# A change to a kernel

A Trainium2 kernel in raw Bass. Each change is traced through the code before it is run; then its result is given, and at the end why.

## The inputs

From the reference program:

~~~python
D_MODEL = 1024
BATCH = 1
SEQ = 512
DEPTH = 2
N_MIXERS = 2
N_A_LAYERS = (DEPTH + 1) // 2
N_B_LAYERS = DEPTH // 2
DIL_CONFIGS = ((128, 1), (512, 4), (2048, 16))
N_GROUPS = len(DIL_CONFIGS)
A_HEADS = 8
A_HEAD_DIM = 128
A_WIDTH = A_HEADS * A_HEAD_DIM
A_QKV_COLS = 3 * N_GROUPS * A_WIDTH
B_HEADS = 8
Q_LORA = 256
KV_LORA = 128
NOPE_DIM = 128
ROPE_DIM = 64
V_DIM = 128
QK_DIM = NOPE_DIM + ROPE_DIM
B_IN_COLS = Q_LORA + KV_LORA + ROPE_DIM
D_FF = 4 * D_MODEL
ROPE_THETA = 10000.0
EPS = 1e-6
Q_BLOCK = 128
NEG_FILL = -1e30
POOL_WINDOWS = (2, 4, 8, 16)
N_POOL_GROUPS = 4
POOL_GROUP_DIM = D_MODEL // 16
POOL_WIDTH = N_POOL_GROUPS * POOL_GROUP_DIM
HEAD_DIM = 64
N_Q_HEADS = D_MODEL // 128
N_KV_HEADS = 2
GROUP = N_Q_HEADS // N_KV_HEADS
Q_WIDTH = N_Q_HEADS * HEAD_DIM
KV_WIDTH = N_KV_HEADS * HEAD_DIM
WINDOW = 128
ROT_DIM = HEAD_DIM // 4
ROPE_THETA_2 = 500000.0
CONV_WIDTH = D_MODEL // 4
CONV_K = 3
N_BRANCHES = 3
FFN_K = 3
ALPHA = (2 * DEPTH) ** 0.25
def setup_inputs(seed=0):
    out = dict(first_inputs(seed))
    for name, value in second_inputs(seed + 1).items():
        if name != "x":
            out[name + "_2"] = value
    return out
def setup_inputs(seed=0):
    import zlib
    import numpy as np
    out = dict(_drawn_inputs(seed))
    spreads = {}
    factors = {'a_q_gain': 6.308,
     'a_k_gain': 5.762,
     'b_q_a_gain': 8.0,
     'b_kv_a_gain': 2.864,
     'b_q_gain': 8.0,
     'b_k_gain': 8.0,
     'pool_scale_2': 2.824,
     'attn_sinks_2': 59.568}
    for name, (base, spread) in spreads.items():
        noise = np.random.default_rng([zlib.crc32(name.encode()), seed]).standard_normal(out[name].shape)
        drawn = base * np.exp(spread * noise) if base else spread * noise
        out[name] = __import__('jax').numpy.asarray(drawn.astype(out[name].dtype))
    for name, factor in factors.items():
        out[name] = (out[name] * factor).astype(out[name].dtype)
    return out
~~~

## The kernel

This version passes the check below. Parts that the changes do not touch are left out, as marked.

~~~python
from contextlib import ExitStack, contextmanager
import numpy as np
import concourse.bass as bass
from concourse import mybir
F32 = mybir.dt.float32
F32R = mybir.dt.float32r
BF16 = mybir.dt.bfloat16
I32 = mybir.dt.int32
ALU = mybir.AluOpType
ACT = mybir.ActivationFunctionType
AX_X = mybir.AxisListType.X
P = 128
S = 512
D = 1024
KT = D // P
# ... lines 16 to 20 left out
NSQ = 4
# ... lines 22 to 25 left out
UP_SETS = D_FF2 // P // 2
# ... lines 27 to 30 left out
H_SCALE = 64.0 ** -0.5
# ... lines 32 to 34 left out
C_IDENT, C_ONES, C_MEAN, C_ROT, C_HALF, C_SWAP = (P * n for n in range(6))
# ... lines 36 to 38 left out
P_MIX, P_FFN, P_AQK, P_BQA, P_BKVA = 0, 16, 32, 38, 40
# ... lines 40 to 44 left out
N_LPAR = L_TAPS + 3 * 4 * UP_SETS
L_MIX = N_LPAR
N_LALL = N_LPAR + 2 * P
A_PAIR = dict(slab=18, group=6, sq=12, qk=12)
# ... lines 49 to 56 left out
H_PARTS = ((0, 3), (3, 2), (5, 2), (7, 4))
H_TWIST = {3: 2, 5: 2, 7: 2}
H_STEPS = 16
HALVES = (slice(0, 256), slice(256, 512))
GATE_LEAD = 10
# ... lines 62 to 68 stand in the diff
class Pos:
    def __init__(self, n, terms=()):
        self.n, self.terms = n, tuple(terms)
    def __add__(self, k):
        return Pos(self.n + k, self.terms)
    def inside(self, per, i):
        return Pos(self.n, self.terms + ((per, i),)) if per else self
    def times(self, k):
        return Pos(self.n * k, [(per * k, i) for per, i in self.terms])
    def value(self, k=0):
        v = self.n + k
        for per, i in self.terms:
            v = i * per + v
        return v
    def mod(self, m):
        assert all(per % m == 0 for per, _ in self.terms), (m, self.n)
        return self.n % m
# ... lines 86 to 88 left out
class Counts:
    NAMES = ("slab", "group", "split", "sq", "qk", "att", "ts", "hl", "ln", "up", "pre", "tw")
    def __init__(self):
        self.at = {name: Pos(0) for name in self.NAMES}
    def take(self, name, k=1):
        at = self.at[name]
        self.at[name] = at + k
        return at
    @contextmanager
    def stage(self, **adds):
        start = dict(self.at)
# ... lines 100 to 105 left out
    def loop(self, eng, runs, adds):
        start = dict(self.at)
# ... lines 108 to 125 left out
def add_waits(eng, sem, pos, k=0):
    if pos.terms or pos.n + k > 0:
        eng.wait_ge(sem, pos.value(k))
def block_program(nc, n_slabs, x_in, weights, consts, tables, masks_a, swaps_a, gains, table_h, layer_in, posn, out):
    with ExitStack() as ctx:
        def sb(name, shape, dt=F32):
            return ctx.enter_context(nc.sbuf_tensor(name, shape, dt))
        def sem(name):
            return ctx.enter_context(nc.semaphore(name))
        XT = sb("XT", [P, KT, S])
        HH = sb("HH", [P, KT, S], F32R)
# ... lines 137 to 144 left out
        lpar = sb("lpar", [P, N_LALL])
# ... lines 146 to 152 left out
        def tiles(at, n=1):
# ... lines 154 to 159 left out
        mean_w, rot_w = cst[:, C_MEAN:C_MEAN + P], cst[:, C_ROT:C_ROT + P]
# ... lines 161 to 164 left out
        sq = tiles3(7, NSQ)
# ... lines 166 to 231 left out
        XT4 = XT[:, :, :].rearrange("p (n k) s -> p n k s", k=2)
# ... lines 233 to 254 left out
        rsH, dsq = tiles(37), tiles(38)
        sq8 = tuple(tiles(at) for at in (20, 21, 22, 23, 21, 13, 14, 15))
        t1H, t2H = tiles(40), tiles(41)
        ps = ctx.enter_context(nc.psum_tensor("ps", [P, 8, S], F32))
        psf = ps[:, :, :].rearrange("p b s -> p (b s)")
# ... lines 260 to 269 left out
        split_src, split_hi, split_done = sem("split_src"), sem("split_hi"), sem("split_done")
        sq_ready, sq_used = sem("sq_ready"), sem("sq_used")
        sq_low, qk_kept, ones_ready = sem("sq_low"), sem("qk_kept"), sem("ones_ready")
        ts_ready = sem("ts_ready")
# ... lines 274 to 294 left out
        gx_sum, gx_hi, gx_done = sem("gx_sum"), sem("gx_hi"), sem("gx_done")
        vt_ready, vt_turned = sem("vt_ready"), sem("vt_turned")
        h_ready = sem("h_ready")
        ln_half, ln_mean, ln_x, ln_tile = sem("ln_half"), sem("ln_mean"), sem("ln_x"), sem("ln_tile")
        ln_rest, ln_off, ln_ms, ln_dsq = sem("ln_rest"), sem("ln_off"), sem("ln_ms"), sem("ln_dsq")
# ... lines 300 to 306 stand in the diff
        tw_first, tw_copied = sem("tw_first"), sem("tw_copied")
        up_sum, up_hi, up_done = sem("up_sum"), sem("up_hi"), sem("up_done")
        up_tap, up_a, up_gate = sem("up_tap"), sem("up_a"), sem("up_gate")
        y_ready, silu_ready = sem("y_ready"), sem("silu_ready")
        block = ctx.enter_context(nc.Block())
        def held(eng, sem):
            eng.sem_inc(sem, 1)
        def bank(g, n):
            return ps[:, 4 * g.mod(2) + n, :]
# ... lines 316 to 321 stand in the diff
            return ps[:, h_bank(g, 4 + j % 2), h * w:(h + 1) * w]
        def h_turned(g, at, n):
            base = h_bank(g, 6) * S + at
            return psf[:, base:base + n]
        def h_out(g):
# ... lines 327 to 341 left out
        def m_scores(j):
            return ps[:, (0, 4, 1)[j % 3], :]
        def tw_bank(g, n):
            return ps[:, 4 * g.mod(2) + n, :].rearrange("p (n t) -> p n t", t=256)
# ... lines 346 to 360 left out
        def m_out(j):
            return ps[:, 3 + 4 * (j % 2), 0:P]
        def wait_set_free(eng, g):
            eng.wait_ge(acc_free[g.mod(2)], g.div(2).times(FREE).value(FREE))
        def wait_taken(eng, g, parts=FREE):
            eng.wait_ge(acc_free[g.mod(2)], g.div(2).times(FREE).value(FREE + parts))
# ... lines 367 to 369 left out
        def _(sp):
            def x_piece(n):
                sp.dma_start(XT[:, 2 * n:2 * n + 2, :], x_in[:, 2 * n:2 * n + 2, :]).then_inc(x_load[n], 16)
# ... lines 373 to 394 left out
            for a, b in pieces:
                done += b - a
                sp.wait_ge(x_final, done)
                sp.dma_start(out[:, a:b, :], XT[:, a:b, :]).then_inc(out_done, 16)
# ... lines 399 to 412 left out
        def _(act):
# ... lines 414 to 417 left out
            def high_part(s, w=SLAB):
                n = s.mod(SLOTS)
                act.wait_ge(w_load[n], s.div(SLOTS).times(16).value(16))
# ... lines 421 to 423 left out
            def less_high_part(s, w=SLAB):
                n = s.mod(SLOTS)
                at = 256 if twisted(s) else 0
                act_f(wl[:, n, at:w], raw[:, n, at:w], ACT.Identity, scale=-1.0).then_inc(w_hi, 1)
# ... lines 428 to 443 left out
            def write_high(dst, src, s):
                act.wait_ge(split_src, s.value(1))
                act_f(dst, src, ACT.Copy).then_inc(split_hi, 1)
            def first_norm(gain):
                n, s, second = c.take("sq", KT), c.take("split", KT), c.take("split", KT)
# ... lines 449 to 454 left out
                def square(t):
                    act_f(sq_first[:, t, :], XT[:, t, :], ACT.Square).then_inc(sq_ready, 1)
# ... lines 457 to 485 left out
                act_f(rs_first, rs_first, ACT.Exp, scale=-0.5).then_inc(ts_ready, 1)
# ... lines 487 to 507 left out
            def gained_high(gain, t):
                act_f(HH[:, t, :], XT[:, t, :], ACT.Identity, scale=par[:, gain + t:gain + t + 1]).then_inc(split_hi, 1)
            def enter_first(gain):
                g, n = c.at["group"] + (-2), c.at["sq"]
                for t in range(4):
# ... lines 513 to 515 left out
                    act_f(sq[:, t, :], XT[:, t, :], ACT.Square).then_inc(sq_ready, 1)
            def enter_second(gain):
# ... lines 518 to 525 left out
                for t in range(4, KT):
                    act_f(sq_late[t - 4], XT[:, t, :], ACT.Square).then_inc(sq_ready, 1)
            def enter_scale():
                g = c.at["group"]
                act.wait_ge(sq_used, c.at["sq"].value(0))
                act_f(rsn, bank(g, 0), ACT.Ln, scale=1.0 / D, bias=cst[:, C_EPS6:C_EPS6 + 1])
                act.drain()
                act_f(rsn, rsn, ACT.Exp, scale=-0.5).then_inc(ts_ready, 1)
                c.take("ts")
            def a_squares(n, tiles_in, first):
                for t in (first, first + 1):
                    add_waits(act, sq_used, n, t - 1)
                    act_f(sq[:, t, :], tiles_in(t), ACT.Square)
                    act_f(sq_hi[:, t % 2, :], tiles_in(t), ACT.Square).then_inc(sq_ready, 1)
# ... lines 540 to 551 left out
            def a_rms(g, n, q, first):
# ... lines 553 to 558 left out
                for t in (first, first + 1):
                    act_f(rs[:, t, :], rs[:, t, :], ACT.Exp, scale=-0.5).then_inc(rs_ready, 1)
# ... lines 561 to 574 left out
            def a_gaps(pair):
                act.wait_ge(ap_g, pair + 1)
                act_f(st_exp, st_gap, ACT.Exp).then_inc(ap_w, 1)
# ... lines 578 to 598 left out
            def a_pair(pair, before, second):
# ... lines 600 to 611 left out
                act_f(vA[:, :, :], ps[:, 4 * g.mod(2):4 * g.mod(2) + 4, :], ACT.Copy).then_inc(acc_free[g.mod(2)], FREE)
# ... lines 613 to 630 left out
            def twist_square(k, i, sp):
# ... lines 632 to 636 left out
                act_f(MH[:, 2 * i:2 * i + 2, :], tw_out, ACT.Square).then_inc(split_hi, 2)
# ... lines 638 to 649 left out
            def ffn(between, layer):
                s0, k0 = c.at["slab"], c.take("tw", 12).n
                def first_quarter():
                    for half in range(2):
                        g, last = set_of(4, *((enter_scale, 3) if half == 0 else ()))
                        s = c.take("split", 4)
                        for t in range(4):
# ... lines 657 to 662 left out
                            act_f(MH[:, 4 * half + t, :], relu[:, t % 2, :], ACT.Square).then_inc(split_hi, 1)
# ... lines 664 to 698 left out
            second = first_norm(P_MIX)
# ... lines 700 to 717 left out
            for t, width in enumerate((256, 128)):
# ... lines 719 to 722 left out
                act_f(rs[:, t, :], rs[:, t, :], ACT.Exp, scale=-0.5).then_inc(lat_rs, 1)
# ... lines 724 to 735 left out
            def m_gained(b, n, first, pair, gain):
                return act_f(m_in[pair % 2][:, first:first + n, :], ps[:, b:b + n, :], ACT.Identity,
                             scale=par[:, gain:gain + 1])
            def m_query_high(b, pair, h):
                act_f(q_hi[pair % 2][h], ps[:, b, :], ACT.Identity, scale=par[:, P_BQK:P_BQK + 1]).then_inc(mn_hi, 1)
            def m_key_high(b, pair, h):
                act_f(k_hi[pair % 2][h], ps[:, b, :], ACT.Copy).then_inc(mn_hi, 1)
            def m_values(b, pair):
                return act_f(vM2[pair % 2][:, :, :], ps[:, b:b + 2, :].rearrange("p b (t s) -> p (b t) s", s=256), ACT.Copy)
            def m_key_scale(b, pair):
# ... lines 746 to 751 left out
                act_f(dst, dst, ACT.Exp, scale=-0.5).then_inc(mp_rs, 1)
            def m_query_scale(b, pair):
# ... lines 754 to 759 left out
                act_f(dst, dst, ACT.Exp, scale=-0.5).then_inc(mp_rs, 1)
# ... lines 761 to 820 left out
            def m_copy(j):
                act.wait_ge(att_t, (a + j).value(1))
                act_f(pTM[:, j % 2, :], ps[:, 2, :], ACT.Copy).then_inc(att_c, 1)
            def m_exp(j):
                act.wait_ge(att_m, (a + j).value(1))
                act_f(smM[j % 3], smM[j % 3], ACT.Exp, scale=q_scale(j), bias=col[:, 2 + j % 2:3 + j % 2],
# ... lines 827 to 830 left out
            def m_exps(j):
# ... lines 832 to 837 left out
                for k, at in enumerate((2, 4, 6)):
# ... lines 839 to 846 left out
            def copy_high(s, first, g):
                for t in range(4):
                    wait_taken(act, g, t + 1)
                    act_f(HH[:, first + t, :], XT[:, first + t, :], ACT.Copy).then_inc(split_hi, 1)
# ... lines 851 to 854 left out
            act.wait_ge(ang_ready, 1)
            act_f(sinH, ang, ACT.Sin)
            act_f(cosH, red, ACT.Sin).then_inc(trig_ready, 1)
            def closing(nslab, beta, end=False):
# ... lines 859 to 865 stand in the diff
                    if t == 4 and not end:
                        high_parts(s + 1, nslab - 3)
                    if t == 7 and not end:
                        high_part(s + (nslab - 2))
# ... lines 870 to 874 left out
                        wait_taken(act, g, t - 3)
                    act_f(sq8[t], XT[:, t, :], ACT.Square).then_inc(sq_ready, 1)
                first, second = HALVES
                act.wait_ge(ln_last, ln.value(1))
# ... lines 879 to 898 stand in the diff
                    if t == 0 and not end:
                        act_f(HH[:, 0, second], XT[:, 0, second], ACT.Identity, bias=bias).then_inc(split_hi, 1)
                        less_high_part(s + (nslab - 2))
                        continue
                    if end:
                        act_f(XT[:, t, :], XT[:, t, :], ACT.Identity, bias=bias).then_inc(x_final, 1)
                        continue
                    act_f(HH[:, t, :], XT[:, t, :], ACT.Identity, bias=bias).then_inc(split_hi, 1)
# ... lines 907 to 940 left out
            def up_twisted(first, sets, more):
# ... lines 942 to 946 left out
                for i in range(2 * sets):
# ... lines 948 to 950 left out
                    for t in range(2):
                        tap = L_TAPS + 4 * (2 * UP_SETS + first + i // 2) + 2 * t + i % 2
                        act_f(up_y[:, t, :], up_out[:, t, :], ACT.Identity, scale=lpar[:, tap:tap + 1])\
# ... lines 954 to 1022 left out
            for layer in turns(c, DEPTH2, H_LAYER):
                hl = c.take("hl")
                g, last = set_of(4, done=2 if layer else 0)
                act.wait_ge(h_ready, hl.value(1))
                act.dma_start(lpar[:, :], layer_in[layer]).then_inc(layer_load, 16)
# ... lines 1028 to 1038 left out
                def values_out():
                    act.wait_ge(vt_turned, hl.value(1))
# ... lines 1041 to 1065 left out
                act.wait_ge(layer_load, hl.times(16).value(16))
                for t in range(2):
                    act.wait_ge(mix_done, hl.times(2).value(t + 1))
# ... lines 1069 to 1083 left out
                def exp_heads(j, a):
# ... lines 1085 to 1088 left out
                    for h in range(2):
                        op = act_f(smH[:, j % 3, h * w:(h + 1) * w], smH[:, j % 3, h * w:(h + 1) * w], ACT.Exp,
                                   scale=H_SCALE, bias=col[:, b + 16 + h:b + 17 + h],
# ... lines 1092 to 1098 left out
                def high(j):
                    act.wait_ge(att_o, (a + j).value(1))
                    at = slice((j % 4) * P, (j % 4 + 1) * P)
                    if j >= 4:
                        act.wait_ge(low_done, hl.times(H_STEPS).value(j - 3))
# ... lines 1104 to 1109 left out
                for i in range(H_STEPS + 3):
# ... lines 1111 to 1130 left out
                    for n, at in ((1, 5), (2, 10)):
                        if i == at:
                            act.wait_ge(w_load[(s + (SLOTS + n)).mod(SLOTS)], (s + (SLOTS + n)).div(SLOTS).times(16).value(16))
# ... lines 1134 to 1175 left out
        def _(pe):
            c = Counts()
            mm = nc.tensor.matmul
            def wait_low(s):
                slot, turns = s.mod(SLOTS), s.div(SLOTS)
                if slot >= FIRST_LOW:
                    pe.wait_ge(w_lo[slot], turns.times(16).value(16))
                elif turns.terms or turns.n:
                    pe.wait_ge(w_lo[slot], turns.times(16).value(0))
# ... lines 1185 to 1203 left out
            def features(nslab, xh, xl, ready, first=0, n_tiles=4, width=512, per_slab=2, between=None, at=1, inside=None,
                         high_ready=None, each_bank=False):
                n_k = nslab * per_slab
                def body(g, slot, k, kt):
                    if 0 < kt < 4 and high_ready is not None:
                        high_ready(1, kt)
                        for t in range(n_tiles):
                            at = k * width + t * P
                            for w in (wh, wl):
                                mm(bank(g, t), w[:, slot, at:at + P], xh[:, first + kt, :], start=False, stop=False,
                                   skip_group_check=True)
                        ready(kt)
                        for t in range(n_tiles):
                            at = k * width + t * P
                            op = mm(bank(g, t), wh[:, slot, at:at + P], xl[:, first + kt, :], start=False, stop=False,
                                    skip_group_check=True)
                        return op
                    if kt == 0 and high_ready is not None:
# ... lines 1222 to 1228 left out
                        for t in range(n_tiles):
                            mm(bank(g, t), wh[:, slot, t * P:(t + 1) * P], xl[:, first, :], start=False, stop=False,
                               skip_group_check=True)
                        return None
                    ready(kt)
                    for t in range(n_tiles):
                        if each_bank and kt == 0:
                            pe.wait_ge(acc_free[g.mod(2)], g.div(2).times(FREE).value(t + 1))
                        at = k * width + t * P
                        for w, x in ((wh, xh), (wh, xl), (wl, xh)):
                            op = mm(bank(g, t), w[:, slot, at:at + P], x[:, first + kt, :],
                                    start=(kt == 0 and w is wh and x is xh), stop=(kt == n_k - 1 and w is wl),
                                    skip_group_check=high_ready is not None)
# ... lines 1242 to 1261 left out
            def keep_clock(g, k):
                for _ in range(k):
                    mm(bank(g, 3), ones, cst[:, 0:S], start=True, stop=True)
# ... lines 1265 to 1273 left out
            def scale_read():
                pe.wait_ge(ts_ready, c.at["ts"].value(0))
# ... lines 1276 to 1518 left out
            mm(ps[:, 2, :], swap_w, m_in[0][:, 2, :], start=True, stop=True).then_inc(mp_turned, 1)
# ... lines 1520 to 1525 left out
            def m_score(j):
                pair, h, r = j // M_PER, j // 4 % 2, slice((j % 4) * P, (j % 4 + 1) * P)
# ... lines 1528 to 1545 left out
            def m_transpose(j):
# ... lines 1547 to 1549 left out
                for b in range(4):
                    op = nc.tensor.transpose(ps[:, 2, b * P:(b + 1) * P], smM[j % 3][:, b * P:(b + 1) * P], ident)
# ... lines 1552 to 1597 left out
            pe.wait_ge(mp_low, M_STEPS)
            features(4, MH, ML, nothing)
            features(4, MH, ML, nothing)
            ffn(1)
            c.take("split", KT)
# ... lines 1603 to 1609 stand in the diff
                    for k in range(2):
                        kt, at = 2 * j + k, k * 512 + t * P
                        for w, x in ((wh, xh), (wh, xl), (wl, xh)):
                            op = mm(bank(g, t), w[:, slot, at:at + P], x[:, kt, :],
                                    start=(kt == 0 and w is wh and x is xh), stop=(kt == n_k - 1 and w is wl))
                    return op
                wait_set_free(pe, g)
                for j in range(nslab - 2):
# ... lines 1618 to 1621 left out
                    if j == 0:
                        wait_set_free(pe, gl)
                        pe.wait_ge(ln_half, ln.value(1))
                        mm(bank(gl, 0), half_w, t1H, start=True, stop=True).then_inc(ln_mean, 1)
                for t in range(4):
# ... lines 1627 to 1629 left out
                        op = products(j, t)
                        if t == 3:
                            op.then_inc(w_used, 1)
                    if t < 3:
# ... lines 1634 to 1645 stand in the diff
                        .then_inc(ln_ms, 1)
                if end:
                    kept = (bank(g, 0), bank(g, 1), bank(g, 2), bank(g, 3), bank(gl, 3))
                    for dst, t in zip(kept, END_ORDER[3:]):
                        mm(dst, ident, XT[:, t, :], start=True, stop=False)
                    pe.wait_ge(off_ready, 1)
# ... lines 1652 to 1658 stand in the diff
                    if half == 0 and ln is not None:
                        pe.wait_ge(hi_half, ln.value(1))
                    else:
                        pe.wait_ge(split_hi, (s + kt).value(1))
                return wait
            def down_pair(ready):
                g, s = c.take("group", 2), c.take("slab", 4)
                for j in range(2):
                    for half in range(2):
# ... lines 1668 to 1671 left out
                        for k in range(2):
                            kt = 2 * j + k
                            ready(kt)
                            for t in range(4):
                                at = k * 512 + t * P
                                for w, x in ((wh, MH), (wh, ML), (wl, MH)):
                                    op = mm(bank(g + half, t), w[:, slot, at:at + P], x[:, kt, :],
                                            start=(kt == 0 and w is wh and x is MH), stop=(kt == 3 and w is wl),
                                            skip_group_check=True)
                        op.then_inc(w_used, 1)
            def up_part(first, sets, ready, high_ready=None):
                s = c.at["split"]
                n_twist = H_TWIST.get(first, 0)
                if n_twist:
                    at = c.at["tw"].n - 24
                    if at % (2 * H_SUMS) == 0:
                        pe.wait_ge(up_done, 4 * (at // (2 * H_SUMS)) + 4)
# ... lines 1689 to 1699 left out
                if first != H_PARTS[-1][0]:
                    features(sets, MH, ML, nothing)
            for layer in turns(c, DEPTH2, H_LAYER):
                hl = c.take("hl")
                entered = c.at["split"] + (-KT)
                features(4, HH, HL, split_ready(entered),
                         high_ready=high_of(entered, c.at["ln"] + (-1) if layer else None))
                def rotate(g, first, n, at=0):
                    for t in range(at, at + n):
                        pe.wait_ge(kq_ready, hl.times(5).value(first + t + 1))
                        mm(bank(g, t), rot_w, qh[:, (first + t + 4) % 5, :], start=True, stop=True).then_inc(rot_done, 1)
                def turn_values(g):
                    pe.wait_ge(vt_ready, hl.value(1))
# ... lines 1713 to 1727 left out
                a = c.take("att", H_STEPS)
# ... lines 1729 to 1740 left out
                def mix():
                    g = c.take("group")
                    wait_set_free(pe, g)
                    pe.wait_ge(layer_load, hl.times(16).value(16))
                    for t in range(2):
                        pe.wait_ge(pool_ready, hl.times(2).value(t + 1))
                        mm(bank(g, t), lpar[:, L_MIX + t * P:L_MIX + (t + 1) * P], pooled[:, t, :], start=True, stop=True)\
                            .then_inc(mix_done, 1)
                def score(j):
                    t, n = j // 4, j % 4
                    keys = slice(0, P) if n == 0 else slice((n - 1) * P, (n + 1) * P)
                    w = P if n == 0 else 2 * P
                    if j == 0:
                        pe.wait_ge(qh_done, hl.times(5).value(5))
                        pe.wait_ge(mix_taken, hl.times(2).value(2))
# ... lines 1756 to 1770 left out
                def output(j):
# ... lines 1772 to 1774 left out
                    if j > 0:
                        pe.wait_ge(att_out, hl.times(H_STEPS).value(j))
# ... lines 1777 to 1815 left out
        def _(dve):
            c = Counts()
            v = nc.vector
            def split(count, make, buf, dst, own=False):
                s = c.take("split", count)
                add_waits(dve, split_done, s, 0)
                for t in range(count + 1):
                    if t < count:
                        if t >= NHF:
                            dve.wait_ge(split_done, (s + t).value(1 - NHF))
                        make(t, buf[:, t % NHF, :]).then_inc(split_src, 1)
# ... lines 1827 to 1832 left out
            def a_lows(n, first):
                for t in (first, first + 1):
                    dve.wait_ge(sq_ready, (n + t).value(1))
                    v.tensor_tensor(sq_lo[:, t % 2, :], sq[:, t, :], sq_hi[:, t % 2, :], ALU.subtract).then_inc(sq_low, 1)
            def first_norm(gain):
                n, s, second = c.take("sq", KT), c.take("split", KT), c.at["split"]
                g = c.take("group") + 1
                c.take("pre")
                dve.sem_inc(split_src, KT)
# ... lines 1842 to 1868 left out
                dve.wait_ge(ts_ready, c.take("ts").value(1))
                scaled = lambda first: lambda t, tile: v.scalar_tensor_tensor(
# ... lines 1871 to 1892 left out
            def enter_second(gain):
                s, n = c.take("split", KT), c.take("sq", KT)
                c.take("pre", 2)
                dve.sem_inc(split_src, KT)
# ... lines 1897 to 1904 left out
                v.tensor_tensor(sq[:, 0, :], sq[:, 0, :], sq_late[0], ALU.add).then_inc(pre_ready, 1)
            def scale_ready():
                dve.wait_ge(ts_ready, c.take("ts").value(1))
# ... lines 1908 to 2031 left out
            def twist_raw(k, s):
                n = s.mod(SLOTS)
                for m in range(2):
                    dve.wait_ge(w_load[n + m], s.div(SLOTS).times(16).value(16))
# ... lines 2036 to 2047 left out
            def gate_raw(u, s):
                n, (t, _, _) = s.mod(SLOTS), unit(u)
                dve.wait_ge(w_load[n], s.div(SLOTS).times(16).value(16))
# ... lines 2051 to 2139 left out
            def ffn(after_first, layer):
                k0, s0 = c.take("tw", 12).n, c.at["slab"]
                def twist_quarter(q):
                    k, sp = k0 + 4 * (q - 1), c.take("split", 8)
                    s = c.at["slab"]
                    dve.sem_inc(split_src, 8)
# ... lines 2146 to 2153 left out
                def first_quarter():
                    for half in range(2):
# ... lines 2156 to 2160 left out
                        dve.sem_inc(split_src, 4)
# ... lines 2162 to 2313 left out
            def m_query_low(b, pair, h):
                dve.wait_ge(mn_hi, 4 * (pair - M_SPLIT) + 1 + h)
                v.scalar_tensor_tensor(out=q_lo[pair % 2][h], in0=ps[:, b, :], scalar=par[:, P_BQK:P_BQK + 1],
                                       in1=q_hi[pair % 2][h], op0=ALU.mult, op1=ALU.subtract).then_inc(mn_low, 1)
            def m_key_low(b, pair, h):
                dve.wait_ge(mn_hi, 4 * (pair - M_SPLIT) + 3 + h)
                v.tensor_tensor(k_lo[pair % 2][h], ps[:, b, :], k_hi[pair % 2][h], ALU.subtract).then_inc(mn_low, 1)
            def m_top(j):
# ... lines 2322 to 2326 left out
                v.tensor_tensor_reduce(out=smM[j % 3], in0=m_scores(j), in1=rs_k[pair % 2][:, h, :], scale=B_SCALE, scalar=NEG,
# ... lines 2328 to 2337 left out
            def m_low(j):
                dve.wait_ge(att_h, (a + j).value(1))
                at = slice((j % 4) * P, (j % 4 + 1) * P)
# ... lines 2341 to 2347 left out
            def reduced(dst, shift):
                v.tensor_scalar(t1H, dst, 1.0 / TWO_PI, 0.25 * shift, ALU.mult, ALU.add)
                dve.drain()
                v.tensor_scalar(t1H, t1H, ROUND, ROUND, ALU.add, ALU.subtract)
                dve.drain()
                for part in (6.28125, 0.0019350051879882812, 3.0199157663446332e-07):
                    v.scalar_tensor_tensor(out=dst, in0=t1H, scalar=-part, in1=dst, op0=ALU.mult, op1=ALU.add)
# ... lines 2355 to 2361 left out
            v.tensor_copy(t2H, posf.bitcast(I32))
            dve.drain()
            v.tensor_scalar(ang, t2H, cst[:, C_FREQ:C_FREQ + 1], None, ALU.mult)
            v.tensor_scalar(red, t2H, cst[:, C_FREQ:C_FREQ + 1], None, ALU.mult)
# ... lines 2366 to 2369 left out
            def copy_low(s, first):
                for t in range(4):
                    dve.wait_ge(split_hi, (s + t).value(first + 1))
                    v.tensor_tensor(HL[:, first + t, :], XT[:, first + t, :], HH[:, first + t, :], ALU.subtract)\
# ... lines 2374 to 2376 left out
            c.take("split", KT)
            copy_low(stream, 4)
            dve.sem_inc(split_src, KT)
            dve.wait_ge(trig_ready, 1)
            v.tensor_scalar(cosH, cosH, cst[:, C_ISROT:C_ISROT + 1], cst[:, C_NOTROT:C_NOTROT + 1], ALU.mult, ALU.add)
# ... lines 2382 to 2388 stand in the diff
                dve.drain()
                add(t1H, x[0], x[1])
                add(t2H, x[2], x[3])
                dve.drain()
                add(t1H, t1H, t2H).then_inc(ln_half, 1)
                dve.wait_ge(ln_mean, ln.value(1))
                for t in range(4):
                    v.tensor_tensor(x[t], x[t], bank(gl, 0), ALU.subtract).then_inc(ln_x, 1)
                for t in range(4, KT):
                    if scale is None:
                        v.tensor_tensor(x[t], x[t], bank(gl, 0), ALU.subtract)
                    else:
                        v.scalar_tensor_tensor(out=x[t], in0=x[t], scalar=scale, in1=bank(gl, 0),
# ... lines 2402 to 2408 left out
                for t in range(4, KT):
                    if t == KT - 1:
                        break
                    dve.wait_ge(ln_tile, ln.times(3).value(t - 3))
                    add(x[t], bank(g, t - 4), x[t]).then_inc(acc_free[g.mod(2)], 1)
                    if t > 4:
                        dve.drain()
                        op = add(t1H, x[4], x[5]) if t == 5 else add(t1H, t1H, x[t])
# ... lines 2417 to 2421 left out
                first, second = HALVES
                wait_used(dve, s + (nslab - 1))
                add(x[KT - 1][:, first], bank(g, 3)[:, first], x[KT - 1][:, first]).then_inc(ln_last, 1)
                add(x[KT - 1][:, second], bank(g, 3)[:, second], x[KT - 1][:, second]).then_inc(acc_free[g.mod(2)], 1)
                dve.wait_ge(sq_half, ln.value(1))
                add(sq8[KT - 1][:, first], sq8[0][:, first], sq8[KT - 1][:, first]).then_inc(ln_sum, 1)
                dve.wait_ge(sq_ready, n.value(KT))
# ... lines 2429 to 2436 stand in the diff
                                                  scalar=lpar[:, gamma + t:gamma + t + 1],
                                                  in1=rsH[:, at], op0=ALU.mult, op1=ALU.mult)
                p = c.take("split", KT)
                def low(t):
                    dve.wait_ge(split_hi, (p + t).value(1))
                    v.scalar_tensor_tensor(out=HL[:, t, :], in0=x[t], scalar=lpar[:, beta + t:beta + t + 1],
# ... lines 2443 to 2462 stand in the diff
                            dve.wait_ge(centred, t + 1 - 2)
                        scaled(END_ORDER[t + 1] if end else t + 1).then_inc(split_src, 1)
                    if t + 2 < (3 if end else KT):
                        op = off(t + 2)
                        if t + 3 == KT:
                            op.then_inc(acc_free[gl.mod(2)], FREE)
                    if not end:
                        low(t)
                    dve.drain()
                if end:
                    return
                for t in range(KT):
                    bias = lpar[:, beta + t:beta + t + 1]
                    v.tensor_scalar(x[t], x[t], bias, None, ALU.add).then_inc(x_final, 1)
            def up_input_sums(n):
                x11, x21, x12, x22 = (XT[:, odd:KT:2, at].rearrange("p (a b) t -> p a b t", b=2)
                                      for odd in range(2) for at in HALVES)
# ... lines 2480 to 2490 left out
            def up_twisted(first, sets, more):
# ... lines 2492 to 2495 left out
                for i in range(2 * sets):
# ... lines 2497 to 2503 left out
                    for t in range(2):
                        dve.wait_ge(up_tap, 2 * (k + i - 24) + t + 1)
                        for w in (1, 0):
                            at = L_TAPS + 4 * (w * UP_SETS + first + i // 2) + 2 * t + i % 2
# ... lines 2508 to 2510 left out
                            v.scalar_tensor_tensor(out=y, in0=up_out[:, t, 0:S - 2 + w], scalar=lpar[:, at:at + 1], in1=y,
# ... lines 2512 to 2518 left out
                    v.tensor_tensor(up_hf, up_silu, up_y[:, 1, :], ALU.mult).then_inc(split_src, 1)
# ... lines 2520 to 2522 left out
            def down_before_twist(sets, scale):
                k, s = c.at["tw"].n, c.at["slab"] + 2 * sets
                twist_raw(k, s)
                residual(sets, 0, scale)
# ... lines 2527 to 2529 left out
                residual(sets, 1, scale)
                twist_raw(k + 2, s + 4)
            def up_part(first, sets):
# ... lines 2533 to 2545 left out
                for k in range(n_twist, sets):
# ... lines 2547 to 2549 left out
                    def tap(w, t):
                        at = L_TAPS + 4 * (w * UP_SETS + first + k) + t
                        return lpar[:, at:at + 1]
                    for w in (1, 0):
                        for t in range(4):
                            if w:
                                dve.wait_ge(y_ready, n.times(4).value(t + 1))
# ... lines 2557 to 2562 left out
                    def make(t, tile):
                        dve.wait_ge(silu_ready, n.times(2).value(t + 1))
# ... lines 2565 to 2574 left out
            for layer in turns(c, DEPTH2, H_LAYER):
                hl, hl_slab = c.take("hl"), c.at["slab"]
# ... lines 2577 to 2603 left out
                def rope(t):
                    g, n = (gq, t + 1) if t < 4 else (gkv, 0)
                    dve.wait_ge(rot_done, hl.times(5).value(n + 1))
                    v.tensor_tensor(t1H, qh[:, t, :], cosH, ALU.mult)
                    v.tensor_tensor(t2H, bank(g, t % 4), sinH, ALU.mult).then_inc(acc_free[g.mod(2)], 1)
# ... lines 2609 to 2637 left out
                dve.wait_ge(layer_load, hl.times(16).value(16))
# ... lines 2639 to 2651 left out
                dve.sem_inc(split_src, 2)
# ... lines 2653 to 2656 left out
                def gated():
                    for t in range(2):
                        v.tensor_tensor(hfH[:, t, :], gb[:, t, :], cy[:, t, :], ALU.mult).then_inc(split_src, 1)
# ... lines 2660 to 2717 left out
                for half in range(2):
                    for b, k in enumerate((1, 2, 1)):
# ... lines 2720 to 2738 left out
                        else:
                            dve.wait_ge(gate_ready, hl.times(4).value(4))
# ... lines 2741 to 2748 left out
                        for t in range(5):
# ... lines 2750 to 2752 left out
                            if t >= 1:
                                m = mg[:, half * 4 + t - 1, :]
                                op = v.tensor_tensor(m, m, sg[:, t - 1, :], ALU.add)
                                if b == 2:
                                    op.then_inc(split_src, 1)
# ... lines 2758 to 2836 left out
        for first, sets in H_PARTS:
# ... lines 2838 to 2922 left out
        for at, name in ((L_LN1G, "ln1_g_2"), (L_LN1B, "ln1_b_2"), (L_LN2G, "ln2_g_2"), (L_LN2B, "ln2_b_2")):
# ... lines 2924 to 2956 left out
~~~

## The check

Each version is built for the chip and then run in the instruction-level simulator with its race detector on. The run must end, and the outputs must be finite and agree with the reference within bounds. A version can fail by a data race, a semaphore race, a deadlock, NaN or inf, wrong values, a read of memory that it has not written, or a refusal by the build. The simulator fills memory that was never written with NaN and refuses most reads of bytes that still belong to an earlier tile. The race detector takes semaphore waits and drains, with what follows from them, as order. Queue order serves between TensorE's matmuls and transposes, except in the row-tile case below; on another engine it does not order a compute instruction's write after an earlier compute instruction's read, whatever the distance. It also counts as data races, when nothing orders them, two engines on one PSUM bank and 32-partition quadrant, reads included; two matmuls from different row tiles of one tiling mode into one bank and quadrant; and two Pool instructions in which different Q7 cores both read or both write the same 16 partitions, the cores being counted from each operand's start partition. A wait on an engine's compute instruction covers its earlier compute instructions. Most reads of SBUF or PSUM bytes last written under another tensor's name are refused, padding included.

## Change 1, to the kernel above

~~~diff
--- before.py
+++ after.py
@@ -62,7 +62,7 @@
 END_ORDER = (0, 1, 2, 4, 5, 6, 7, 3)
 H_SUMS = sum(H_TWIST.values())
 H_GATES = ((0, 2), (1, 0), (1, 1), (1, 2))
-H_LAYER = dict(slab=120, group=32 + 2 * len(H_PARTS) + H_SUMS + len(H_GATES) + 1, split=4 + 8 + 8 + 2 * UP_SETS + 8, att=16, hl=1, sq=16, ln=2, ts=2,
+H_LAYER = dict(slab=120, group=32 + 2 * len(H_PARTS) + H_SUMS + len(H_GATES) + 1, split=4 + 8 + 8 + 2 * UP_SETS + 8, att=16, hl=1, sq=16, ln=2,
                up=UP_SETS - H_SUMS, tw=2 * H_SUMS)
 def paired(first):
     return first in H_TWIST and first != H_PARTS[-1][0]
@@ -300,7 +300,7 @@
         ln_var, x_final = sem("ln_var"), sem("x_final")
         ln_last, ln_sum, sq_half = sem("ln_last"), sem("ln_sum"), sem("sq_half")
         off_ready, centred = sem("off_ready"), sem("centred")
-        rs_half, src_half, hi_half = sem("rs_half"), sem("src_half"), sem("hi_half")
+        rs_half, hi_half = sem("rs_half"), sem("hi_half")
         dve_held, pe_held = sem("dve_held"), sem("pe_held")
         xs_ready, xs_sum, xs_hi, xs_done = sem("xs_ready"), sem("xs_sum"), sem("xs_hi"), sem("xs_done")
         raw_taken, tw_hi, tw_low, tw_sum = sem("raw_taken"), sem("tw_hi"), sem("tw_low"), sem("tw_sum")
@@ -316,6 +316,10 @@
         def flat(g, at, n):
             base = 4 * S * g.mod(2) + at
             return psf[:, base:base + n]
+        def off_half(g, k):
+            return bank(g, 1 + 2 * k)[:, 0:256]
+        def off_halves(g):
+            return ps[:, 4 * g.mod(2) + 1:4 * g.mod(2) + 4:2, 0:256]
         def h_bank(g, at):
             return (4 * g.mod(2) + at) % 8
         def h_scores(g, j, h, w):
@@ -859,7 +863,6 @@
                 g, s, gl = c.take("group"), c.take("slab", nslab) + SLOTS, c.take("group")
                 n, ln = c.take("sq", KT), c.take("ln")
                 x0 = ln.times(4)
-                c.take("ts")
                 if not end:
                     high_parts(s, 1)
                 for t in range(KT):
@@ -879,20 +882,17 @@
                 act_f(sq8[KT - 1][:, first], XT[:, KT - 1, first], ACT.Square).then_inc(sq_half, 1)
                 wait_taken(act, g)
                 act_f(sq8[KT - 1][:, second], XT[:, KT - 1, second], ACT.Square).then_inc(sq_ready, 1)
-                act.wait_ge(ln_off, ln.value(1))
-                act_f(dsq, bank(gl, 1), ACT.Square).then_inc(ln_dsq, 1)
+                for k, at in enumerate(HALVES):
+                    act.wait_ge(ln_off, ln.times(2).value(1 if end else k + 1))
+                    act_f(dsq[:, at], bank(gl, 1)[:, at] if end else off_half(gl, k), ACT.Square).then_inc(ln_dsq, 1)
                 if end:
                     act_f(t2H, bank(gl, 1), ACT.Copy, scale=-1.0).then_inc(off_ready, 1)
                 for k, at in enumerate(HALVES):
                     act.wait_ge(ln_var, ln.times(2).value(k + 1))
                     act_f(rsH[:, at], rsH[:, at], ACT.Ln, bias=cst[:, C_EPS5:C_EPS5 + 1])
                     act.drain()
-                    act_f(rsH[:, at], rsH[:, at], ACT.Exp, scale=-0.5).then_inc(ts_ready if k else rs_half, 1)
+                    act_f(rsH[:, at], rsH[:, at], ACT.Exp, scale=-0.5).then_inc(rs_half, 1)
                 p = c.take("split", KT)
-                if not end:
-                    act.wait_ge(src_half, ln.value(1))
-                    act_f(HH[:, 0, first], XT[:, 0, first], ACT.Identity, bias=lpar[:, beta:beta + 1])\
-                        .then_inc(hi_half, 1)
                 for k, t in enumerate(END_ORDER if end else range(KT)):
                     act.wait_ge(split_src, (p + k).value(1))
                     bias = lpar[:, beta + t:beta + t + 1]
@@ -1603,7 +1603,6 @@
             def closing(nslab, xh, xl, end=False):
                 g, s, gl = c.take("group"), c.take("slab", nslab), c.take("group")
                 ln, n = c.take("ln"), c.take("sq", KT)
-                c.take("ts")
                 n_k = 2 * nslab
                 def products(j, t):
                     slot = (s + j).mod(SLOTS)
@@ -1634,12 +1633,18 @@
                         op.then_inc(ln_tile, 1)
                 pe.wait_ge(ln_rest, ln.value(1))
                 first, second = HALVES
-                mm(bank(gl, 1), mean_w, t1H, start=True, stop=False, skip_group_check=True)
+                if end:
+                    mm(bank(gl, 1), mean_w, t1H, start=True, stop=False, skip_group_check=True)
+                else:
+                    for k, at in enumerate(HALVES):
+                        mm(off_half(gl, k), mean_w, t1H[:, at], start=True, stop=False)
                 pe.wait_ge(ln_last, ln.value(1))
-                mm(bank(gl, 1)[:, first], mean_w, XT[:, KT - 1, first], start=False, stop=False, skip_group_check=True)
+                off = mm(bank(gl, 1)[:, first], mean_w, XT[:, KT - 1, first], start=False, stop=not end, skip_group_check=end)
+                if not end:
+                    off.then_inc(ln_off, 1)
                 wait_taken(pe, g)
-                mm(bank(gl, 1)[:, second], mean_w, XT[:, KT - 1, second], start=False, stop=True,
-                   skip_group_check=True).then_inc(ln_off, 1)
+                mm(bank(gl, 1)[:, second] if end else off_half(gl, 1), mean_w, XT[:, KT - 1, second], start=False, stop=True,
+                   skip_group_check=end).then_inc(ln_off, 1)
                 for k, b in enumerate((2, 0)):
                     pe.wait_ge(ln_sum, ln.times(2).value(k + 1))
                     mm(bank(gl, b)[:, HALVES[k]], mean_w, sq8[KT - 1][:, HALVES[k]], start=True, stop=True)\
@@ -1652,7 +1657,7 @@
                     for dst in kept:
                         mm(dst, ident, t2H, start=False, stop=True).then_inc(centred, 1)
                 else:
-                    keep_clock(gl, 2)
+                    keep_clock(g, 2)
                 return c.take("split", KT)
             def high_of(s, ln=None):
                 def wait(half, kt=0):
@@ -2382,7 +2387,7 @@
             dve.drain().then_inc(h_ready, 1)
             def closing(nslab, scale, gamma, beta, end=False):
                 g, s, gl = c.take("group"), c.take("slab", nslab), c.take("group")
-                ln, ts, n = c.take("ln"), c.take("ts"), c.take("sq", KT)
+                ln, n = c.take("ln"), c.take("sq", KT)
                 x = [XT[:, t, :] for t in range(KT)]
                 def add(dst, a, b):
                     return v.tensor_tensor(dst, a, b, ALU.add)
@@ -2429,8 +2434,9 @@
                 add(sq8[KT - 1][:, second], sq8[0][:, second], sq8[KT - 1][:, second]).then_inc(ln_sum, 1)
                 def off(t):
                     if end:
-                        return v.tensor_tensor(x[t], x[t], t2H, ALU.add)
-                    return v.tensor_tensor(x[t], x[t], bank(gl, 1), ALU.subtract)
+                        return v.tensor_tensor(x[t], x[t], bank(gl, 1), ALU.subtract)
+                    halves = x[t].rearrange("p (h t) -> p h t", h=2)
+                    return v.tensor_tensor(halves, halves, off_halves(gl), ALU.subtract)
                 def scaled(t, at=slice(0, S)):
                     source = (bank(g, t - 4) if t >= 4 else bank(gl, 3)) if end and t >= 3 else x[t]
                     return v.scalar_tensor_tensor(out=x[t][:, at], in0=source[:, at],
@@ -2443,20 +2449,23 @@
                                            in1=HH[:, t, :], op0=ALU.add, op1=ALU.subtract).then_inc(split_done, 1)
                 def variance(k, b):
                     at = HALVES[k]
+                    dve.wait_ge(ln_dsq, ln.times(2).value(k + 1))
+                    v.tensor_tensor(x[0][:, at], x[0][:, at], bank(gl, 1)[:, at] if end else off_half(gl, k), ALU.subtract)
                     dve.wait_ge(ln_ms, ln.times(2).value(k + 1))
                     v.tensor_tensor(rsH[:, at], bank(gl, b)[:, at], dsq[:, at], ALU.subtract).then_inc(ln_var, 1)
-                dve.wait_ge(ln_dsq, ln.value(1))
-                variance(0, 2)
                 if end:
                     dve.wait_ge(off_ready, 1)
-                off(0)
+                variance(0, 2)
                 variance(1, 0)
+                dve.wait_ge(rs_half, ln.times(2).value(1))
+                scaled(0, first)
+                if not end:
+                    dve.drain()
+                    v.tensor_scalar(HH[:, 0, first], x[0][:, first], lpar[:, beta:beta + 1], None, ALU.add).then_inc(hi_half, 1)
+                dve.wait_ge(rs_half, ln.times(2).value(2))
+                scaled(0, second).then_inc(split_src, 1)
                 off(1)
                 dve.drain()
-                dve.wait_ge(rs_half, ln.value(1))
-                scaled(0, first).then_inc(src_half, 1)
-                dve.wait_ge(ts_ready, ts.value(1))
-                scaled(0, second).then_inc(split_src, 1)
                 for t in range(KT):
                     if t + 1 < KT:
                         if end and t + 1 >= 3:
~~~

### Trace

1. The diff, hunk by hunk.
- `H_LAYER`: drops `ts=2`; counter "ts".
- Semaphores: `src_half` is removed.
- New views: `off_half(g, k)` is bank 1+2k of set g, columns 0:256; `off_halves(g)` is banks 1 and 3, shape [128, 2, 256].
- ScalarE `closing`: `c.take("ts")` removed.
- ScalarE `closing`: `dsq` written per half after `ln_off`; `ln_dsq` and `rs_half` rise twice; the `src_half`/`hi_half` block is removed.
- TensorE `closing`: `c.take("ts")` removed.
- TensorE: when not `end`, the offset is formed in banks gl1 and gl3, and `ln_off` rises twice.
- TensorE: `keep_clock(gl, 2)` becomes `keep_clock(g, 2)`, bank g3.
- VectorE: `ts` removed.
- VectorE `off`: at `end` reads `bank(gl, 1)` in place of `t2H`; otherwise `off_halves(gl)`.
- VectorE `variance` and the tail: `x[0]` is centred per half, VectorE writes `HH[:, 0, first]` and raises `hi_half`, and `off(1)` moves later.

2. Counter "ts". All three engines drop their take, `H_LAYER` drops the 2 per layer, and the `ts_ready` increment and wait in `closing` both go. The printed lines stay balanced.

3. Semaphore values. `ln=2` and `DEPTH` 2 give closings ln = 0, 1, 2, 3, with `end` expected on the last; the calls are left out.
- `ln_off`: ln=0 reaches 1, 2; ScalarE waits 1, 2. ln=2 reaches 5, 6; waits 5, 6. At ln=3 one increment gives 7, and both waits are `ln.times(2).value(1)` = 7.
- `ln_dsq`, `rs_half`: two increments each closing, waits 2·ln+1 and 2·ln+2, from 1, 2 up to 7, 8.
- `hi_half`: one increment in each closing that is not `end`; TensorE waits `ln.value(1)` as before.
Every wait has its increment, each from a single engine.

4. A cycle? VectorE `variance(0)` needs `ln_dsq` 1, which needs ScalarE past `wait_taken(act, g)` and `ln_off` 1. Those need VectorE's `ln_last` and last `acc_free[g]` increment, both earlier in its stream. `ln_ms` needs `ln_sum`, also earlier. At `end`, `off_ready` comes from ScalarE after the two squares, with no wait on VectorE's `ln_var` before it. No cycle forms.

5. Accumulation flags, not `end`. Bank gl1 columns 0:256 get `start=True` from `t1H[:, first]`, then `XT[:, 7, first]` with `stop=True`. Bank gl3 columns 0:256 get `start=True` from `t1H[:, second]`, then `XT[:, 7, second]`. Each group owns its bank. `bank(gl, 1)[:, first]` equals `off_half(gl, 0)`. The variance matmuls use gl2 and gl0. `keep_clock` left on gl would have overwritten gl3; it now writes g3.

6. Is g3 free for `keep_clock(g, 2)`? Its last reader is `add(x[KT - 1][:, second], bank(g, 3)[:, second], ...)`, which raises `acc_free[g.mod(2)]`. TensorE passes `wait_taken(pe, g)` before it. The next group on set g is also written by TensorE, in queue order. That wait closes it.

7. Banks gl1 and gl3, not `end`. Can two engines meet on one bank?
- ScalarE reads gl1 after `ln_off` 2·ln+1, the last TensorE write there; TensorE then writes gl3, gl2, gl0.
- ScalarE reads gl3 after `ln_off` 2·ln+2.
- VectorE reads gl1 after `ln_dsq` 2·ln+1 and gl3 after 2·ln+2, the increments on ScalarE's only reads of those banks.
- `off(1)` to `off(7)` come later; `off(7)` at t=5 raises `acc_free[gl]`, covering its earlier reads.
`off_halves` steps two banks in a later dimension and stays inside `ps`; one PSUM input only. All ordered.

8. The `end` path on gl1. ScalarE reads it twice for `dsq`, then once more: `act_f(t2H, bank(gl, 1), ACT.Copy, scale=-1.0).then_inc(off_ready, 1)`. VectorE now reads gl1 in `variance` and `off`. Could it overlap that copy? `if end: dve.wait_ge(off_ready, 1)` was moved ahead of `variance(0, 2)`, which closes it. TensorE's `kept` banks are g0 to g3 and gl3, never gl1. Subtracting the bank equals adding its negation, so `off(1)` and `off(2)` keep their values. At `end` the loop calls `off(2)` only, as `t + 2 < 3`.

9. Read after write on `x[0]` within VectorE. `variance(0)` writes `x[0][:, first]`; `scaled(0, first)` reads it with no drain between. The Trainium skill, "VectorE: DVE Perf Modes", warns that the per-op pipeline flush does not make a same-engine read after write safe. Is there a semaphore chain? The `rsH` subtraction that follows raises `ln_var` 1 and covers the earlier write. ScalarE waits on it, runs Ln, drain, Exp, and raises `rs_half` 1, on which VectorE waits. The second half has the same chain through `ln_var` 2 and `rs_half` 2. Closed by `dve.wait_ge(rs_half, ...)`.

10. Write after read on `x[0]`. ScalarE's `Square` of `XT[:, 0, :]` precedes `sq_ready` reaching `n.value(KT)`, which VectorE waits on. VectorE's own earlier reads are covered through `ln_sum`, `ln_last` and `ln_dsq`. At `end` the identity matmuls read `END_ORDER[3:]` = 4, 5, 6, 7, 3, not tiles 0 to 2.

11. `off(1)` moved. It is followed by `dve.drain()`, then `scaled(1)` at t=0. At t=0 `low(0)` waits `split_hi` p+1 and reads `HH[:, 0, :]` and `x[0]`. VectorE's own writes to `HH[:, 0, first]` and `x[0]` lie before that drain; ScalarE's second half is covered by `split_hi`. ScalarE's write of `HH[:, 0, second]` waits `split_src` p+1 from `scaled(0, second)`. Nothing is left open here.

12. The new write of `HH[:, 0, first]` by VectorE.
- Input: `dve.drain()` stands between `scaled(0, first)` and the `tensor_scalar`.
- Earlier readers: TensorE matmuls on `HH` precede the `ln_ms` matmuls that VectorE waited on. Earlier VectorE reads of `HH` precede its drains.
- `lpar`: VectorE holds `dve.wait_ge(layer_load, ...)` and already reads these columns.
- Values: `x + beta`, the same as Identity with bias. Whatever rounding lands in `HH`, `low(0)` forms `x + beta - HH` against it.
- Legality: `HH` is `F32R`, 4 bytes, in SBUF, one SBUF tensor input plus a pointer scalar. Whether VectorE may write a float32r output, the Trainium skill does not say. The declarations of `HL` and `wl` are left out. The printed lines show no violated rule; this point stays uncertain.

13. The removed block carried one wait, `src_half`, ordering ScalarE's read of `XT[:, 0, first]`; that read is gone too. TensorE still gets the first half through `hi_half` and the rest through `split_hi`. `dsq` halves are rewritten only after the previous closing's `ln_var` waits on ScalarE.

14. Weighing. The counts agree on all four closings, no cycle appears, each group has its own bank, and the arithmetic is unchanged. The riskiest new access is VectorE's read of `bank(gl, 1)` at `end` beside ScalarE's copy, closed by `dve.wait_ge(off_ready, 1)` ahead of `variance(0, 2)`. Next comes the undrained `x[0]` read, closed through `rs_half`. The residual risks are a refusal of the float32r output and an order hidden in omitted lines. The forecast is a pass.

Verdict before the run: it passes the check (chance of passing: 82 in 100).

### Result

The version passed the check. It also gave the right result on a Trainium2 chip.

## Why change 1 passed

A near version failed with a data race:

~~~text
PsumBankConflict: PSUM bank conflict (core 0): Activation READ(ps) and the earlier PE WRITE(ps) both use PSUM bank 1, partitions 0-31, and nothing orders them: the earlier instruction is PE instruction #9228 and engine Activation is only synchronized with PE instructions through #9227.
Prior Instruction I-15976 :  PE Matmult wait:S[acc_free1]>=200 out=[dt.float32@ps_set+768:[[4096, 128], [1, 256]]] in=[dt.float32@XT_set+3840:[[4096, 128], [1, 256]], dt.float32@cst_set+256:[[774, 128], [1, 128]]] start_tensor_calc=False stop_tensor_calc=True tile_size=(128, 128) tile_position=(0, 0)  update:S[ln_off]++1
[cut]
~~~

From that version to this one (the hunks that bear on the fault; one other is left out):

~~~diff
--- before.py
+++ after.py
@@ -317,4 +317,8 @@
             base = 4 * S * g.mod(2) + at
             return psf[:, base:base + n]
+        def off_half(g, k):
+            return bank(g, 1 + 2 * k)[:, 0:256]
+        def off_halves(g):
+            return ps[:, 4 * g.mod(2) + 1:4 * g.mod(2) + 4:2, 0:256]
         def h_bank(g, at):
             return (4 * g.mod(2) + at) % 8
@@ -880,6 +884,6 @@
                 act_f(sq8[KT - 1][:, second], XT[:, KT - 1, second], ACT.Square).then_inc(sq_ready, 1)
                 for k, at in enumerate(HALVES):
-                    act.wait_ge(ln_off, ln.times(2).value(k + 1))
-                    act_f(dsq[:, at], bank(gl, 1)[:, at], ACT.Square).then_inc(ln_dsq, 1)
+                    act.wait_ge(ln_off, ln.times(2).value(1 if end else k + 1))
+                    act_f(dsq[:, at], bank(gl, 1)[:, at] if end else off_half(gl, k), ACT.Square).then_inc(ln_dsq, 1)
                 if end:
                     act_f(t2H, bank(gl, 1), ACT.Copy, scale=-1.0).then_inc(off_ready, 1)
@@ -1630,11 +1634,16 @@
                 pe.wait_ge(ln_rest, ln.value(1))
                 first, second = HALVES
-                mm(bank(gl, 1), mean_w, t1H, start=True, stop=False, skip_group_check=True)
+                if end:
+                    mm(bank(gl, 1), mean_w, t1H, start=True, stop=False, skip_group_check=True)
+                else:
+                    for k, at in enumerate(HALVES):
+                        mm(off_half(gl, k), mean_w, t1H[:, at], start=True, stop=False)
                 pe.wait_ge(ln_last, ln.value(1))
-                mm(bank(gl, 1)[:, first], mean_w, XT[:, KT - 1, first], start=False, stop=True,
-                   skip_group_check=True).then_inc(ln_off, 1)
+                off = mm(bank(gl, 1)[:, first], mean_w, XT[:, KT - 1, first], start=False, stop=not end, skip_group_check=end)
+                if not end:
+                    off.then_inc(ln_off, 1)
                 wait_taken(pe, g)
-                mm(bank(gl, 1)[:, second], mean_w, XT[:, KT - 1, second], start=False, stop=True,
-                   skip_group_check=True).then_inc(ln_off, 1)
+                mm(bank(gl, 1)[:, second] if end else off_half(gl, 1), mean_w, XT[:, KT - 1, second], start=False, stop=True,
+                   skip_group_check=end).then_inc(ln_off, 1)
                 for k, b in enumerate((2, 0)):
                     pe.wait_ge(ln_sum, ln.times(2).value(k + 1))
@@ -1649,5 +1658,5 @@
                         mm(dst, ident, t2H, start=False, stop=True).then_inc(centred, 1)
                 else:
-                    keep_clock(gl, 2)
+                    keep_clock(g, 2)
                 return c.take("split", KT)
             def high_of(s, ln=None):
@@ -2439,7 +2451,9 @@
                     at = HALVES[k]
                     dve.wait_ge(ln_dsq, ln.times(2).value(k + 1))
-                    off(0, at)
+                    v.tensor_tensor(x[0][:, at], x[0][:, at], bank(gl, 1)[:, at] if end else off_half(gl, k), ALU.subtract)
                     dve.wait_ge(ln_ms, ln.times(2).value(k + 1))
                     v.tensor_tensor(rsH[:, at], bank(gl, b)[:, at], dsq[:, at], ALU.subtract).then_inc(ln_var, 1)
+                if end:
+                    dve.wait_ge(off_ready, 1)
                 variance(0, 2)
                 variance(1, 0)
~~~

The change lets ScalarE square the first half of the offset before TensorE has written the second. The rule comes from the Trainium skill, "PSUM — Partial Sum Buffer": two engines on one bank and quadrant collide even on disjoint columns, so the guard goes by bank. The message applies it.

The near version kept both halves in `bank(gl, 1)` and raised `ln_off` after each. ScalarE's first read, likely the `Square` into `dsq`, waited only for the first increment (synchronized through #9227). #9228 is I-15976, which waits on `acc_free1`, reads `XT_set+3840` (7·512 + 256) and writes `ps_set+768` (512 + 256): bank 1, `second`.

Here `off_half(g, k)` is `bank(g, 1 + 2 * k)[:, 0:256]`. The second half lands in bank 3 of the set, and the first `ln_off` increment sits on the last matmul into bank 1. `keep_clock(g, 2)` keeps the filler matmuls off `bank(gl, 3)`.

At `end` one bank still holds both halves, but `off.then_inc(ln_off, 1)` is skipped, so ScalarE waits for the last write. `dve.wait_ge(off_ready, 1)` keeps VectorE off that bank until ScalarE's copy into `t2H` completes. The earlier kernel was protected by a single `ln_off` increment on the last matmul.

The trace in hindsight. Step 7 decided it: ScalarE reads gl1 after the last TensorE write there, the order the near version lacked. Steps 3 and 8 closed the `end` path; the values 7 for `ln_off` and 7, 8 for `rs_half` recount at ln=3.

Step 3 rested on left-out lines: it took the loop count from `DEPTH` although the loop uses `DEPTH2`, and assumed `end` comes last. Steps 10 and 12 relied on earlier reads and drains that are partly left out. The doubt in step 12, VectorE writing `F32R` `HH`, is settled: the build accepted it and the chip result was right.

To carry over. When one PSUM result is split into column halves with a semaphore increment per half, check that each half has its own bank, that the reader waits for the last matmul into the shared bank, or that TensorE waits for the reader before it writes that bank again. Then check every other user of the newly occupied bank, filler matmuls included.
